# A change to a kernel

A Trainium2 kernel in raw Bass. Each change is traced through the code before it is run; then its result is given, and at the end why.

## The inputs

From the reference program:

~~~python
D_MODEL = 1024
BATCH = 1
SEQ = 512
DEPTH = 1
ATTN_HEAD_DIM = 64
ATTN_WIDTH = D_MODEL // 2
ATTN_HEADS = ATTN_WIDTH // ATTN_HEAD_DIM
GLA_HEADS = 4
GLA_VAL_WIDTH = D_MODEL // 2
GLA_KEY_WIDTH = GLA_VAL_WIDTH // 2
GLA_DK = GLA_KEY_WIDTH // GLA_HEADS
GLA_DV = GLA_VAL_WIDTH // GLA_HEADS
GLA_GATE_RANK = 16
GLA_TAU = 16.0
GLA_CHUNK = 64
MIX_WIDTH = ATTN_WIDTH + GLA_VAL_WIDTH
IN_SPLITS = (ATTN_WIDTH, ATTN_WIDTH, ATTN_WIDTH,
             GLA_KEY_WIDTH, GLA_KEY_WIDTH, GLA_VAL_WIDTH, GLA_VAL_WIDTH, 2 * GLA_GATE_RANK)
IN_WIDTH = sum(IN_SPLITS)
DILATED_BRANCHES = ((128, 1), (512, 4), (2048, 16))
HALF_SPAN = 64
T5_BUCKETS = 32
T5_MAX_DISTANCE = 1024
NEG_INF = -1e30
N_EXPERTS = 32
TOP_K = 4
D_FF = D_MODEL
SWIGLU_LIMIT = 7.0
SWIGLU_ALPHA = 1.702
MOE_BLOCK = 128
NORM_EPS = 1e-5
kernel_name = "hybrid_dilated_attn_gla_moe_encoder"
_drawn_inputs = setup_inputs
def setup_inputs(seed: int = 0) -> dict:
    key = jax.random.key(seed)
    ks = jax.random.split(key, 20)
    f32 = jnp.float32
    nrm = lambda k, shape, s: jax.random.normal(k, shape, f32) * s
    return {
        "x": nrm(ks[0], (BATCH, SEQ, D_MODEL), 1.0),
        "norm1_g": 1.0 + nrm(ks[1], (DEPTH, D_MODEL), 0.02),
        "w_in": nrm(ks[2], (DEPTH, D_MODEL, IN_WIDTH), D_MODEL ** -0.5),
        "rel_bias": nrm(ks[3], (T5_BUCKETS, ATTN_HEADS), 0.5),
        "gla_wg_fwd": nrm(ks[4], (DEPTH, GLA_GATE_RANK, GLA_KEY_WIDTH), GLA_GATE_RANK ** -0.5),
        "gla_bg_fwd": nrm(ks[5], (DEPTH, GLA_KEY_WIDTH), 0.1),
        "gla_wg_bwd": nrm(ks[6], (DEPTH, GLA_GATE_RANK, GLA_KEY_WIDTH), GLA_GATE_RANK ** -0.5),
        "gla_bg_bwd": nrm(ks[7], (DEPTH, GLA_KEY_WIDTH), 0.1),
        "gla_norm_g": 1.0 + nrm(ks[8], (DEPTH, GLA_VAL_WIDTH), 0.02),
        "w_out": nrm(ks[9], (DEPTH, MIX_WIDTH, D_MODEL), MIX_WIDTH ** -0.5),
        "norm2_g": 1.0 + nrm(ks[10], (DEPTH, D_MODEL), 0.02),
        "router_w": nrm(ks[11], (DEPTH, D_MODEL, N_EXPERTS), D_MODEL ** -0.5),
        "router_b": nrm(ks[12], (DEPTH, N_EXPERTS), 0.01),
        "moe_w1": nrm(ks[13], (DEPTH, N_EXPERTS, D_MODEL, 2 * D_FF), D_MODEL ** -0.5),
        "moe_b1": nrm(ks[14], (DEPTH, N_EXPERTS, 2 * D_FF), 0.01),
        "moe_w2": nrm(ks[15], (DEPTH, N_EXPERTS, D_FF, D_MODEL), D_FF ** -0.5),
        "moe_b2": nrm(ks[16], (DEPTH, N_EXPERTS, D_MODEL), 0.01),
        "final_g": 1.0 + nrm(ks[17], (D_MODEL,), 0.02),
    }
def setup_inputs(seed=0):
    import zlib
    import numpy as np
    out = dict(_drawn_inputs(seed))
    spreads = {}
    factors = {'moe_b1': 8.0, 'moe_b2': 8.0, 'final_g': 2.874}
    for name, (base, spread) in spreads.items():
        noise = np.random.default_rng([zlib.crc32(name.encode()), seed]).standard_normal(out[name].shape)
        drawn = base * np.exp(spread * noise) if base else spread * noise
        out[name] = __import__('jax').numpy.asarray(drawn.astype(out[name].dtype))
    for name, factor in factors.items():
        out[name] = (out[name] * factor).astype(out[name].dtype)
    return out
~~~

## The kernel

This version passes the check below. Parts that the changes do not touch are left out, as marked.

~~~python
from contextlib import ExitStack
import numpy as np
import concourse.bass as bass
from concourse import mybir
F32 = mybir.dt.float32
I32 = mybir.dt.int32
U32 = mybir.dt.uint32
ALU = mybir.AluOpType
ACT = mybir.ActivationFunctionType
AX = mybir.AxisListType
P = 128
D, SEQ = 1024, 512
NT, NK = SEQ // P, D // P
HA, DH = 8, 64
HG, DK, DV = 4, 64, 128
CH = 64
NCH = SEQ // CH
RANK, TAU = 16, 16.0
IN_W = 3104
OFF_AQ, OFF_AK, OFF_AV, OFF_GQK, OFF_GV, OFF_GO, OFF_GZ = 0, 512, 1024, 1536, 2048, 2560, 3072
EPS = 1e-5
E, TOPK, FF = 32, 4, 1024
NF = FF // P
LIMIT, ALPHA = 7.0, 1.702
SLOTS = 96
MAXB = E + SEQ * TOPK // SLOTS
COLS = MAXB + 2
GR = 32
NG = SLOTS // GR
NJ = P // GR
THR = (SEQ - 1) // SLOTS
PAD = 4096
NEG = -1e30
REL = 1024
TW = SEQ + 3 * P
CI, CU, CO, CIO, CTH = 0, 128, 256, 384, 480
NCF = CTH + THR
CSEL = 0
CTK = CSEL + NG * P
CJ = CTK + NT * TOPK
NCL = CJ + 1
V1, V2, VB, VG, NV = 0, 8, 16, 20, 24
def shape_constants():
# ... lines 44 to 50 left out
    for g in range(NG):
        cl[:, CSEL + g * P:CSEL + (g + 1) * P] = p[:, None] == GR * g + p[None, :] % GR
    cl[:, CTK:CTK + NT * TOPK] = np.repeat(P * np.arange(NT), TOPK)[None, :] + p[:, None] - PAD
    cl[:, CJ] = NJ * PAD + p // GR
    s, c = np.arange(P)[:, None], np.arange(P)[None, :]
    same = s // CH == c // CH
    ci = np.zeros((P, 2 * P), np.int32)
# ... lines 58 to 70 left out
def pre_jobs():
# ... lines 72 to 77 left out
    jobs += [(("kst", i), "a") for i in range(4)]
    jobs += [(("ds", i, par), "v") for i in range(4) for par in ((1, 0) if i < 2 else (0, 1))]
    for t in range(NT):
        jobs += [(("at", t, par), "v") for par in range(2)]
# ... lines 82 to 103 left out
def encoder_block(nc, x, norm1_g, norm2_g, bg_f, bg_b, gla_g, w_in, rel_bias, wg_f, wg_b, w_out, router_w, router_b,
                  w1, b1, w2, b2, final_g, const_f, const_late, const_i, const_rel, out):
    ctx = ExitStack()
    def sem(name):
        return ctx.enter_context(nc.semaphore(name))
    ARENA = 24832
    FIXED = 28350
    arena = ctx.enter_context(nc.sbuf_tensor("arena", [P, ARENA], F32))
    fixed = ctx.enter_context(nc.sbuf_tensor("fixed", [P, FIXED], F32))
    def view(buf, at, *shape, parts=P, dt=F32):
        n = int(np.prod(shape))
        a = buf[0:parts, at:at + n]
        if dt is not F32:
            a = a.bitcast(dt)
        if len(shape) == 2:
            a = a.rearrange("p (a b) -> p a b", a=shape[0])
        if len(shape) == 3:
            a = a.rearrange("p (a b c) -> p a b c", a=shape[0], b=shape[1])
        if len(shape) == 4:
            a = a.rearrange("p (a b c d) -> p a b c d", a=shape[0], b=shape[1], c=shape[2])
        return a
    R = [4096 * i for i in range(7)]
# ... lines 126 to 131 left out
    KD, KS = view(arena, R[2], 4, 512), view(arena, R[2] + 2048, 4, 512)
    ST = view(arena, R[0], 4, NCH, DV)
    KN = view(arena, R[1], 4, NT, P)
    AB = view(arena, R[3], 4, 512)
    OS = view(arena, R[3] + 2048, NT, 512)
    WO = view(arena, R[4], NK, D)
# ... lines 138 to 140 left out
    def take(n):
        nonlocal at
        at += n
        return at - n
# ... lines 145 to 147 left out
    X = view(fixed, o_x, NT, D)
    NTt = view(fixed, o_nt, NK, SEQ)
    MIX = view(fixed, o_nt, NK, SEQ)
    XN = view(fixed, o_qk, NT, D)
    QK = view(fixed, o_qk, NK, SEQ)
    AV = view(fixed, o_av, NT, 512)
    SG = view(fixed, o_av, NT, 512)
    GQ, GK = view(fixed, o_gqk, 2, SEQ), view(fixed, o_gqk + 1024, 2, SEQ)
    GV, GO = view(fixed, o_gv, NT, 512), view(fixed, o_go, NT, 512)
    ZT = view(fixed, o_zt, SEQ, parts=32)
    LP = [view(fixed, o_gqk, NT, SEQ), view(fixed, o_gv, NT, SEQ)]
    PT = view(fixed, o_go, NT, NT, P)
    RELF = view(fixed, o_go, REL, parts=HA)
    OH = view(fixed, o_gv, REL, parts=33)
    TB = view(fixed, o_t, 4, TW)
    AO = view(fixed, o_a, NT, 512)
    HN = view(fixed, o_qk, NT, D)
    HT = view(fixed, o_gqk, 2, NK, P)
    OHT = view(fixed, o_gqk + 3584, NT, TOPK, E)
    OHV = view(fixed, o_nt + 512, NT, TOPK, E)
    MSEL = view(fixed, o_gqk + 4096, NT, E)
    RK = view(fixed, o_nt + 1152, NT, E)
    LG = view(fixed, o_gqk + 4224, NT, E)
    MX = view(fixed, o_gqk + 4352, NT, 8)
    IX = view(fixed, o_gqk + 4384, NT, 8, dt=U32)
    IXF = view(fixed, o_gqk + 4416, NT, 8)
    GT = view(fixed, o_nt + 1504, NT, TOPK)
    RA, SA, OV, CA = (view(fixed, o_nt + 1520 + 16 * i, NT * TOPK) for i in range(4))
    OVC = view(fixed, o_nt + 1584, NT * TOPK, THR)
    CMP = view(fixed, o_nt + 1664, E, THR)
    NB = view(fixed, o_nt + 1824, E)
    BE = view(fixed, o_nt + 1856, E)
    BS = view(fixed, o_nt + 1888, E)
    EF = view(fixed, o_nt + 1920, MAXB, parts=1)
    g4 = view(fixed, o_nt + 1984, NT, 1)
    EC = view(fixed, o_nt + 2048, MAXB, E, parts=1)
    GM = view(fixed, o_nt + 3800, NT, E)
    ONS = view(fixed, o_gqk + 2048, NT * TOPK, SLOTS)
    ONC = view(fixed, o_av, 2, NT * TOPK, COLS)
    T96 = view(fixed, o_av + 1760, 2, COLS, parts=SLOTS)
    XG = view(fixed, o_qk, D, parts=SLOTS)
    XT = view(fixed, o_qk + 1024, NK, SLOTS)
    HB = view(fixed, o_nt, NG, 2 * FF // NJ)
    SGM = view(fixed, o_nt + 1536, NG, FF // NJ)
    ACTV = view(fixed, o_nt + 2304, NG, FF // NJ)
    ATT = view(fixed, o_gqk, NG, 2, NJ, GR)
    YN = view(fixed, o_gqk + 768, NG, D // NJ)
    o_l = o_t + 2304
    CL = view(fixed, o_l, NCL)
    SID = view(fixed, o_l + NCL, NG, COLS, dt=I32)
    GAT = view(fixed, o_l + NCL + NG * COLS, NG, COLS)
    TOK = view(fixed, o_l + NCL + 2 * NG * COLS, COLS, parts=SLOTS, dt=I32)
    B1T = view(fixed, o_t, 2 * FF // NJ)
    B1Q = view(fixed, o_t + 512, 2 * FF // NJ)
    FG = view(fixed, o_a, D)
    CF = view(fixed, take(NCF), NCF)
    CIt = view(fixed, take(2 * P), 2 * P, dt=I32)
    VT = view(fixed, take(NV), NV)
    GI = view(fixed, take(1), 1, parts=SLOTS, dt=I32)
    SI = view(fixed, take(NG), NG, dt=I32)
    GTC = view(fixed, take(NG), NG)
    GMT = view(fixed, o_a + 1024, SEQ, parts=E)
    B2R = view(fixed, o_t + 1024, D, parts=E)
    EG = view(fixed, take(32), 4, NCH)
# ... lines 212 to 216 left out
    EMAP = view(fixed, take(64), 64, parts=1, dt=I32)
    RB = view(fixed, take(E), E)
    held = view(fixed, take(3 + NG), 3 + NG)
    RWs = view(fixed, o_t + 2048, NK, E)
    assert at <= FIXED, at
    VRW = view(fixed, o_zt, P, parts=NV)
    RX = view(fixed, o_zt + 128, HA, parts=33)
    WGt = view(fixed, o_t + 3 * FF, 2, 256, parts=32)
    JUNK = view(fixed, o_a, D)
    SCM = view(fixed, o_a, 512)
# ... lines 227 to 229 left out
    bank = [ctx.enter_context(nc.psum_tensor(f"bank{i}", [P, 512], F32)) for i in range(8)]
    rel_d = nc.dram_tensor("rel_d", [HA, REL], F32)
    hn_d = nc.dram_tensor("hn_d", [SEQ, D], F32)
    sum_d = nc.dram_tensor("sum_d", [SEQ * NJ, D // NJ], F32)
# ... lines 234 to 242 left out
    def bank_of(name):
        return bank[index[name] % 8]
    def wait_empty(eng, *names):
        most = {}
        for n in names:
            j = index[n]
            most[jobs[j][1]] = max(most.get(jobs[j][1], 0), emptied[j])
        for e, v in most.items():
            eng.wait_ge(bank_empty[e], v)
    def wait_full(eng, name):
        eng.wait_ge(bank_full, index[name] + 1)
# ... lines 254 to 271 left out
    s_exg, s_exr = sem("top_logits_ready"), sem("top_exp_ready")
    s_tabr = sem("table_ready")
    s_acc0 = sem("residual_stored")
    s_emap = sem("expert_map_ready")
    s_w1 = [sem(f"w1_slot{k}_loaded") for k in range(NK)]
    s_w2 = [sem(f"w2_slot{k}_loaded") for k in range(NF // 2)]
    s_used = sem("weight_slot_used")
    s_idx, s_gath, s_yst = sem("indices_copied"), sem("tokens_gathered"), sem("y_added")
    s_xtp, s_xt = sem("x_transposed"), sem("xt_ready")
    s_b1 = sem("b1_loaded")
    s_b1p, s_b1z = sem("b1_spread"), sem("b1_buffer_zero")
# ... lines 283 to 289 left out
    PE_PER_BLOCK = NK + NF // 2
    LATE = 3
    STEPS = 9
# ... lines 293 to 295 left out
    def _(sp):
# ... lines 297 to 311 left out
        sp.wait_ge(s_b1z, 1)
        sp.dma_start(B1Q[::GR, :], b1[0, :].rearrange("(j n) -> j n", j=NJ)).then_inc(s_b1, 16)
        sp.dma_start(B2R, b2).then_inc(s_b2, 16)
        wait_full(sp, ("wo", NT - 1, 1))
# ... lines 316 to 320 left out
        with sp.Fori(1, blocks) as g:
            e = sp.value_load(EMAP[0:1, bass.ds(g, 1)], min_val=0, max_val=E - 1)
            sp.wait_ge(s_b1p, g)
            sp.dma_start(B1Q[::GR, :], b1[bass.ds(e, 1), :].rearrange("e (j n) -> (e j) n", j=NJ)).then_inc(s_b1, 16)
            for k in range(NK):
                sp.wait_ge(s_used, PE_PER_BLOCK * g - PE_PER_BLOCK + k + 1)
                sp.dma_start(W1[:, k, :],
                             w1[bass.ds(e, 1), k * P:(k + 1) * P, :].rearrange("e p n -> (e p) n")
                             ).then_inc(s_w1[k], 16)
            for f in range(NF // 2):
                sp.wait_ge(s_used, PE_PER_BLOCK * g - PE_PER_BLOCK + NK + f + 1)
                sp.dma_start(W2[:, 2 * f:2 * f + 2, :],
                             w2[bass.ds(e, 1), 2 * f * P:(2 * f + 2) * P, :].rearrange("e (a p) n -> p (e a) n", p=P)
                             ).then_inc(s_w2[f], 16)
        nb = sp.value_load(EMAP[0:1, MAXB:MAXB + 1], min_val=E, max_val=MAXB)
        sp.wait_ge(s_b1p, nb)
        sp.dma_start(B1Q[::GR, :], b1[0, :].rearrange("(j n) -> j n", j=NJ)).then_inc(s_b1, 16)
        sp.wait_ge(s_yst, 48 * nb)
        rows = sum_d.ap().rearrange("(t p j) n -> t p (j n)", p=P, j=NJ)
        for t in range(NT):
            sp.dma_start(X[:, t, :], rows[t]).then_inc(s_yl[t], 16)
# ... lines 342 to 346 left out
    def _(pe):
        done = [0]
        def begin(name):
            j = index[name]
            assert j == done[0], (name, jobs[done[0]])
            done[0] += 1
            if j >= 8:
                pe.wait_ge(bank_empty[jobs[j - 8][1]], emptied[j - 8])
            return bank[j % 8]
        def full(ins):
            ins.then_inc(bank_full, 1)
# ... lines 358 to 374 left out
        def features(name, w, c):
            b = begin(name)
            for k in range(NK):
                m = pe.matmul(b[:, :], w[:, k, c * P:(c + 1) * P], NTt[:, k, :], start=k == 0, stop=k == NK - 1)
            full(m)
        def tokens(name, w, t):
            b = begin(name)
            for k in range(NK):
                m = pe.matmul(b[:, :], NTt[:, k, t * P:(t + 1) * P], w[:, k, :], start=k == 0, stop=k == NK - 1)
            full(m)
# ... lines 385 to 414 left out
        for i in range(4):
            wait_empty(pe, ("kst", i))
            for par in ((1, 0) if i < 2 else (0, 1)):
                b = begin(("ds", i, par))
                r = slice(CH * par, CH * par + CH)
                for t in range(NT):
                    for hh in range(2):
# ... lines 422 to 426 left out
        def scores(t):
            for par in range(2):
                b = begin(("at", t, par))
                r = slice(DK * par, DK * par + DK)
                for fc in range(2):
                    for d in range(2):
                        i = 2 * d + fc
                        n = 2 * fc + d
                        m = pe.matmul(b[:, n * P:(n + 1) * P], KD[r, i, t * P:(t + 1) * P],
                                      QD[r, i, t * P:(t + 1) * P], start=True, stop=True)
                full(m)
        def gla_out(t):
            wait_empty(pe, ("at", t, 1))
            if t == 0:
                wait_empty(pe, ("ds", 3, 1))
            for par in range(2):
                b = begin(("o", t, par))
                r = slice(DK * par, DK * par + DK)
                for fc in range(2):
                    col = slice(fc * DV, (fc + 1) * DV)
                    h = 2 * fc + par
                    for d in range(2):
                        slot = 2 * fc + d
                        m = pe.matmul(b[:, col], AB[:, 2 * (t % 2) + par, slot * P:(slot + 1) * P],
                                      GV[:, t, h * DV:(h + 1) * DV], start=d == 0, stop=False, skip_group_check=True)
                    parts = [(d, half) for d in range(2) for half in range(2)
                             if (d, 2 * t + half) not in ((0, 0), (1, NCH - 1))]
                    for q, (d, half) in enumerate(parts):
                        i, n = 2 * d + fc, 2 * t + half
                        m = pe.matmul(b[CH * half:CH * half + CH, col], QD[r, i, n * CH:(n + 1) * CH],
                                      ST[r, i, n, :], start=False, stop=q == len(parts) - 1, skip_group_check=True)
                full(m)
        for t in range(NT):
# ... lines 460 to 463 left out
        for i in range(HA + 2):
            if i < HA:
                r = slice(DH * (i % 2), DH * (i % 2) + DH)
                for t in range(NT):
                    b = begin(("s", i, t))
# ... lines 469 to 552 left out
        for g in range(NG):
            m = pe.matmul(b[:, g * 2 * COLS:(g + 1) * 2 * COLS], CL[0:SLOTS, CSEL + g * P:CSEL + (g + 1) * P],
                          T96, start=True, stop=True)
        full(m)
        assert done[0] == len(jobs)
        def x_transposes(n):
            pe.wait_ge(s_gath, n)
            for q in range(2):
                for c in range(4):
                    k = 4 * q + c
                    m = pe.transpose(bank[6 + q][:, c * SLOTS:(c + 1) * SLOTS], XG[:, k * P:(k + 1) * P],
                                     ident[0:SLOTS, 0:SLOTS])
                m.then_inc(s_xtp, 1)
        def hidden(r, k):
            for j in range(NJ):
                m = pe.matmul(bank[r][GR * j:GR * (j + 1), :], XT[:, k, GR * r:GR * (r + 1)],
                              W1[:, k, 512 * j:512 * (j + 1)], start=k == 0, stop=k == NK - 1)
            return m
        def product(r, f2):
            for c in range(2):
                for j in range(NJ):
                    m = pe.matmul(bank[3 + r // 2][GR * j:GR * (j + 1), 256 * (r % 2):256 * (r % 2 + 1)],
                                  ATT[:, r, c, f2, :], W2[:, 2 * f2 + c, 256 * j:256 * (j + 1)],
                                  start=f2 == 0 and c == 0 and r != 1, stop=f2 == NF // 2 - 1 and c == 1,
                                  skip_group_check=True)
            return m
# ... lines 579 to 597 left out
            def act_transposes(r):
                pe.wait_ge(s_act, NG * g + r + 1)
                for c in range(2):
                    m = pe.transpose(bank[r][:, c * P:(c + 1) * P], ACTV[:, r, c * P:(c + 1) * P], ident)
                m.then_inc(s_atp, 1)
            act_transposes(0)
            x_transposes(16 * g + 32)
            pe.wait_ge(s_at, NG * g + 1)
            for f2 in range(2):
                pe.wait_ge(s_w2[f2], 16 * g + 16)
                product(0, f2)
            act_transposes(1)
            pe.wait_ge(s_w2[2], 16 * g + 16)
            product(0, 2)
            pe.wait_ge(s_at, NG * g + 2)
            for f2 in range(3):
                product(1, f2)
            pe.wait_ge(s_w2[3], 16 * g + 16)
            product(0, 3)
            act_transposes(2)
            product(1, 3).then_inc(s_yf, 1)
            pe.wait_ge(s_at, NG * g + 3)
            for f2 in range(4):
                product(2, f2).then_inc(s_used, 1)
        nb = pe.value_load(EMAP[0:1, MAXB:MAXB + 1], min_val=E, max_val=MAXB)
        pe.wait_ge(s_yn, NG * nb)
        pe.wait_ge(s_xt, 2 * nb + 2)
        pe.wait_ge(s_b2, 16)
        for t in range(NT):
            for n in range(2):
                pe.matmul(bank[2 * t + n][:, :], GMT[:, t * P:(t + 1) * P], B2R[:, n * 512:(n + 1) * 512],
                          start=True, stop=True).then_inc(s_gb, 1)
    @block.gpsimd
    def _(pool):
        pool.memset(held, 0.0)
        pool.memset(RX, 1.0).then_inc(s_ms, 1)
        pool.memset(WGt, 0.0).then_inc(s_ms, 1)
        pool.wait_ge(s_ms, 2)
        pool.dma_start(RX[0:E, :], rel_bias).then_inc(s_rel, 16)
        pool.dma_start(WGt[0:RANK, 0, :], wg_f).then_inc(s_wg, 16)
        pool.dma_start(WGt[RANK:2 * RANK, 1, :], wg_b).then_inc(s_wg, 16)
        pool.wait_ge(s_sq, NT)
        pool.memset(AO[:, 0:2, :], 1.0).then_inc(s_ms, 1)
        pool.wait_ge(s_ms, 3)
        pool.memset(AO[:, 0, bass.ds(0, NCH, CH)], 0.0).then_inc(s_ms, 1)
        pool.memset(AO[:, 1, bass.ds(CH - 1, NCH, CH)], 0.0).then_inc(s_ms, 1)
        wait_full(pool, ("aqk", 3))
        pool.memset(AB, 0.0).then_inc(s_zero, 1)
        def hold(n):
            pool.tensor_tensor(held[:, 2 + n:3 + n], held[:, 0:1], held[:, 1:2], ALU.add)
        wait_empty(pool, ("s", HA - 1, NT - 1))
        pool.memset(B1Q, 0.0).then_inc(s_b1z, 1)
        last_token, last_row = (pool.to_reg(n - 1) for n in (SEQ, SEQ * NJ))
        pool.wait_ge(s_hst, 16)
        wait_full(pool, ("hT", NT - 1, 1))
        pool.memset(XG, 0.0).then_inc(s_idx, 1)
        pool.wait_ge(s_tabr, 1)
        pool.tensor_copy(GI, TOK[:, 0:1]).then_inc(s_idx, 1)
        pool.wait_ge(s_idx, 2)
        pool.indirect_dma_start(out=XG, out_offset=None, in_=hn_d.ap(),
                                in_offset=bass.IndirectOffsetOnAxis(GI, 0),
                                bounds_check=last_token, oob_is_err=False).then_inc(s_gath, 16)
        pool.wait_ge(s_tabr, 2)
        pool.wait_ge(s_acc0, 16)
        blocks = pool.value_load(EMAP[0:1, MAXB:MAXB + 1], min_val=E, max_val=MAXB)
        with pool.Fori(0, blocks) as g:
            pool.wait_ge(s_gath, 16 * g + 16)
            pool.wait_ge(s_xtp, 2 * g + 2)
            pool.tensor_copy(GI, TOK[:, bass.ds(g + 1, 1)]).then_inc(s_idx, 1)
            pool.wait_ge(s_idx, 2 * g + 3)
            hold(NG)
            pool.indirect_dma_start(out=XG, out_offset=None, in_=hn_d.ap(),
                                    in_offset=bass.IndirectOffsetOnAxis(GI, 0),
                                    bounds_check=last_token, oob_is_err=False).then_inc(s_gath, 16)
            pool.tensor_copy(SI, SID[:, :, bass.ds(g, 1)].rearrange("p a b -> p (a b)")).then_inc(s_idx, 1)
            pool.wait_ge(s_idx, 2 * g + 4)
            for r in range(NG):
                pool.wait_ge(s_yn, NG * g + r + 1)
                hold(r)
                pool.indirect_dma_start(out=sum_d.ap(), out_offset=bass.IndirectOffsetOnAxis(SI[:, r:r + 1], 0),
                                        in_=YN[:, r, :], in_offset=None, bounds_check=last_row, oob_is_err=False,
                                        compute_op=ALU.add).then_inc(s_yst, 16)
            pool.wait_ge(s_yst, 48 * g + 48)
    @block.scalar
    def _(act):
        chain = [0]
        def link(ins):
            chain[0] += 1
            ins.then_inc(ch_a, 1)
            act.wait_ge(ch_a, chain[0])
        def emptied_by(ins):
            ins.then_inc(bank_empty["a"], 1)
        def plain(name, dst, scale=1.0):
            wait_full(act, name)
            emptied_by(act.activation(dst, bank_of(name)[:, :], ACT.Copy, scale=scale))
        act.dma_start(CIt, const_i).then_inc(s_const, 16)
        act.dma_start(OH, const_rel).then_inc(s_oh, 16)
        act.wait_ge(s_x, 16)
        for t in range(NT):
            if t:
                act.wait_ge(s_sq, t)
            act.activation(JUNK, X[:, t, :], ACT.Square, accum_out=st4[:, t:t + 1]).then_inc(s_sq, 1)
        act.wait_ge(s_var, 1)
        act.activation(st4, st4, ACT.Sqrt).then_inc(s_sd, 1)
        wait_full(act, ("rel", 1))
        emptied_by(act.activation(RELF[:, 512:1024], bank_of(("rel", 1))[0:HA, :], ACT.Copy))
        wait_empty(act, ("rel", 0), ("rel", 1))
        act.dma_start(rel_d.ap(), RELF).then_inc(s_relst, 16)
        wait_empty(act, ("vec",))
        for k in range(1, NK, 2):
            plain(("nT", k), NTt[:, k, :], VT[:, V1 + k:V1 + k + 1])
        for c in range(4):
            plain(("gqk", c), (GQ if c < 2 else GK)[:, c % 2, :], 0.125 if c < 2 else 1.0)
        for i in range(4):
            wait_empty(act, ("gate", i))
            link(act.activation(gT_[:, i, :], gA[:, i, :], ACT.Abs))
            link(act.activation(gT_[:, i, :], gT_[:, i, :], ACT.Exp, scale=-1.0))
            act.activation(gT_[:, i, :], gT_[:, i, :], ACT.Ln, bias=1.0).then_inc(s_ln, 1)
        wait_full(act, ("rel", 1))
        act.wait_ge(s_relst, 16)
        wait_full(act, ("gate", 3))
        for h in range(4):
            act.dma_start(TB[:, h, :], bass.AP(rel_d, h * REL, [[1, P], [1, TW]])).then_inc(s_tb[h], 16)
        for t in range(NT):
            plain(("gv", t), GV[:, t, :])
        for t in range(NT):
            plain(("go", t), GO[:, t, :])
        wait_empty(act, ("go", NT - 1))
        for t in range(NT):
            act.activation(SG[:, t, :], GO[:, t, :], ACT.Exp, scale=-1.0).then_inc(s_sge, 1)
        for i in range(4):
            act.wait_ge(s_b, i + 1)
            act.wait_ge(s_gd, i + 1)
            first = 0 if i >= 2 else CH - 1
            act.activation(EG[:, i, :], gB[:, i, bass.ds(first, NCH, CH)], ACT.Exp, scale=1.0 / TAU).then_inc(s_ex, 1)
            act.activation(QD[:, i, :], gB[:, i, :], ACT.Exp, scale=1.0 / TAU).then_inc(s_ex, 1)
            act.activation(KD[:, i, :], gB[:, i, :], ACT.Exp, scale=-1.0 / TAU).then_inc(s_ex, 1)
# ... lines 735 to 750 left out
        def probs(h):
            act.wait_ge(s_neg, h + 1)
            if h >= 2:
                wait_empty(act, ("pt", h - 2, NT - 1))
            for t in range(NT):
                act.activation(LP[h % 2][:, t, :], LP[h % 2][:, t, :], ACT.Exp, bias=mx4[:, h % 2, t:t + 1],
                               accum_out=den4[:, h % 4, t:t + 1]).then_inc(s_p, 1)
            if h < 4:
                act.dma_start(TB[:, h, :], bass.AP(rel_d, (h + 4) * REL, [[1, P], [1, TW]])
                              ).then_inc(s_tb[h], 16)
        for i in range(HA + 2):
            if i == 0:
                for h in range(HG):
                    plain(("gT", h), MIX[:, 4 + h, :], VT[:, VG + h:VG + h + 1])
            if i < HA:
                probs(i)
            if 1 <= i <= HA:
                h = i - 1
                for t in (1, 3):
                    wait_full(act, ("pt", h, t))
                    emptied_by(act.activation(PT[:, t, :, :], bank_of(("pt", h, t))[:, :].rearrange("p (a b) -> p a b", b=P), ACT.Copy))
        for c in (1, 3):
            plain(("aT", c), MIX[:, c, :])
        wait_full(act, ("s", HA - 1, NT - 1))
        act.wait_ge(s_neg, HA)
        act.dma_start(RWs, router_w.rearrange("(k p) e -> p k e", p=P)).then_inc(s_rw, 16)
        act.dma_start(CL, const_late).then_inc(s_rw, 16)
        act.dma_start(RB, bass.AP(router_b.tensor, 0, [[0, P], [1, E]])).then_inc(s_rw, 16)
        def transposed(t):
            wait_full(act, ("hT", t, 1))
            emptied_by(act.activation(HT[:, t % 2, 4:8, :],
                                      bank_of(("hT", t, 1))[:, :].rearrange("p (a b) -> p a b", b=P), ACT.Copy))
        wait_full(act, ("aT", 3))
        for t in range(NT):
            wait_empty(act, ("wo", t, 1))
            act.activation(JUNK, X[:, t, :], ACT.Square, accum_out=st4[:, t:t + 1]).then_inc(s_sq, 1)
            act.wait_ge(s_var, 3 + t)
            act.activation(st4[:, t:t + 1], st4[:, t:t + 1], ACT.Sqrt).then_inc(s_sd, 1)
            if t:
                transposed(t - 1)
        transposed(NT - 1)
        act.wait_ge(s_xn, 2 * NT)
        act.dma_start(hn_d.ap().rearrange("(t p) d -> p t d", p=P), HN).then_inc(s_hst, 16)
        act.dma_start(sum_d.ap().rearrange("(t p j) n -> p t (j n)", p=P, j=NJ), X).then_inc(s_acc0, 16)
        act.wait_ge(s_exg, 1)
        act.activation(GT, GT, ACT.Exp).then_inc(s_exr, 1)
        wait_full(act, ("gmT",))
        emptied_by(act.activation(GMT, bank_of(("gmT",))[0:E, :], ACT.Copy))
        act.dma_start(FG, bass.AP(final_g.tensor, 0, [[0, P], [1, D]])).then_inc(s_fg, 16)
        act.wait_ge(s_emap, 1)
        blocks = act.value_load(EMAP[0:1, MAXB:MAXB + 1], min_val=E, max_val=MAXB)
        with act.Fori(0, blocks) as g:
            def sigmoid(r):
                act.wait_ge(s_gi, NG * g + r + 1)
                act.activation(SGM[:, r, :], HB[:, r, 0:512:2], ACT.Sigmoid, scale=ALPHA).then_inc(s_sig, 1)
            def transposed_act(r):
                act.wait_ge(s_atp, NG * g + r + 1)
                act.activation(ATT[:, r, :, :, :].rearrange("p c j t -> p (c j t)"),
                               bank[r][:, 0:256], ACT.Copy).then_inc(s_at, 1)
            sigmoid(0)
            sigmoid(1)
            transposed_act(0)
            sigmoid(2)
            transposed_act(1)
            transposed_act(2)
            act.wait_ge(s_idx, 2 * g + 3)
            act.wait_ge(s_gc, g + 1)
            for r in range(NG):
                if r < 2:
                    act.wait_ge(s_yf, g + 1)
                else:
                    act.wait_ge(s_used, PE_PER_BLOCK * g + PE_PER_BLOCK)
                act.activation(YN[:, r, :], bank[3 + r // 2][:, 256 * (r % 2):256 * (r % 2 + 1)], ACT.Copy,
                               scale=GTC[:, r:r + 1]).then_inc(s_yn, 1)
        for t in range(NT):
            act.wait_ge(s_acc, t + 1)
            act.activation(HB[:, 0:2, :].rearrange("p a b -> p (a b)"), X[:, t, :], ACT.Square,
                           accum_out=st4[:, t:t + 1]).then_inc(s_sq, 1)
            act.wait_ge(s_var, 7 + t)
            act.activation(st4[:, t:t + 1], st4[:, t:t + 1], ACT.Sqrt).then_inc(s_sd, 1)
    @block.vector
    def _(v):
        chain = [0]
        def link(ins):
            chain[0] += 1
            ins.then_inc(ch_v, 1)
            v.wait_ge(ch_v, chain[0])
        def emptied_by(ins):
            ins.then_inc(bank_empty["v"], 1)
        def chunks(a):
            return a.rearrange("p (n c) -> p n c", c=CH)
        def bcast(a, n):
            return a.unsqueeze(len(a.shape)).to_broadcast([*a.shape, n])
        def inv_root(stat, n, nth, k):
            v.tensor_scalar(stat, stat, 1.0 / k, EPS, ALU.mult, ALU.add).then_inc(s_var, 1)
            v.wait_ge(s_sd, nth)
            link(v.reciprocal(stat, stat))
        v.wait_ge(s_const, 32)
        wait_full(v, ("vec",))
        emptied_by(v.tensor_copy(VT, bank_of(("vec",))[:, 0:NV]))
        wait_full(v, ("rel", 0))
        emptied_by(v.tensor_copy(RELF[:, 0:512], bank_of(("rel", 0))[0:HA, :]))
        v.wait_ge(s_sq, NT)
        inv_root(st4, NT, 1, D)
        for t in range(NT):
            v.tensor_scalar(XN[:, t, :], X[:, t, :], st4[:, t:t + 1], None, ALU.mult).then_inc(s_xn, 1)
        wait_empty(v, ("vec",))
        for k in range(0, NK, 2):
            wait_full(v, ("nT", k))
            emptied_by(v.tensor_scalar(NTt[:, k, :], bank_of(("nT", k))[:, :], VT[:, V1 + k:V1 + k + 1], None, ALU.mult))
        wait_full(v, ("gz",))
        emptied_by(v.tensor_copy(ZT, bank_of(("gz",))[0:32, :]))
        for i in range(4):
            wait_full(v, ("gate", i))
            emptied_by(v.tensor_scalar(gA[:, i, :], bank_of(("gate", i))[:, :], VT[:, VB + i:VB + i + 1], None,
                                       ALU.add))
        v.wait_ge(s_ms, 5)
        wait_full(v, ("go", NT - 1))
        for i in range(4):
            v.wait_ge(s_ln, i + 1)
            link(v.scalar_tensor_tensor(gA[:, i, :], gA[:, i, :], 0.0, gT_[:, i, :], ALU.min, ALU.subtract))
            rev = slice(None, None, -1 if i >= 2 else 1)
            v.tensor_tensor_scan(gB[:, i, rev], AO[:, i // 2, rev], gA[:, i, rev], 0.0,
                                 ALU.mult, ALU.add).then_inc(s_b, 1)
            v.wait_ge(s_b, i + 1)
            first = 0 if i >= 2 else CH - 1
            v.tensor_tensor(chunks(KS[:, i, :]), bcast(gB[:, i, bass.ds(first, NCH, CH)], CH), chunks(gB[:, i, :]),
                            ALU.subtract).then_inc(s_gd, 1)
        for t in range(NT):
            v.wait_ge(s_sge, t + 1)
            link(v.tensor_scalar(SG[:, t, :], SG[:, t, :], 1.0, None, ALU.add))
            link(v.reciprocal(SG[:, t, :], SG[:, t, :]))
            v.tensor_tensor(GO[:, t, :], GO[:, t, :], SG[:, t, :], ALU.mult).then_inc(s_sgd, 1)
        wait_empty(v, ("gqk", 3))
        for i in range(4):
            v.wait_ge(s_ex, 4 * i + 4)
            v.tensor_tensor(KS[:, i, :], KS[:, i, :], GK[:, i % 2, :], ALU.mult).then_inc(s_k, 1)
            v.tensor_tensor(KD[:, i, :], KD[:, i, :], GK[:, i % 2, :], ALU.mult).then_inc(ch_v, 1)
            v.tensor_tensor(QD[:, i, :], QD[:, i, :], GQ[:, i % 2, :], ALU.mult).then_inc(ch_v, 1)
            chain[0] += 2
        v.wait_ge(ch_v, chain[0])
        for i in range(4):
            back = i >= 2
            wait_full(v, ("ds", i, 1 if back else 0))
            v.wait_ge(s_ex, 4 * i + 4)
            order = range(NCH - 1, 0, -1) if back else range(NCH - 1)
            for q, n in enumerate(order):
                add = bank_of(("ds", i, n % 2))[:, (n // 2) * DV:(n // 2 + 1) * DV]
                to = n - 1 if back else n + 1
                if q == 0:
                    ins = v.tensor_copy(ST[:, i, to, :], add)
                else:
                    ins = v.scalar_tensor_tensor(ST[:, i, to, :], ST[:, i, n, :], EG[:, i, n:n + 1], add,
                                                 ALU.mult, ALU.add)
                if q < NCH - 3:
                    link(ins)
                else:
                    emptied_by(ins)
                    wait_empty(v, ("ds", i, n % 2))
        mask = CIt[:, 0:2 * P].rearrange("p (d c) -> p d c", d=2)
        v.wait_ge(s_zero, 1)
# ... lines 912 to 923 left out
        for t in range(NT):
            wait_empty(v, ("o", t, 1))
            link(v.tensor_tensor(AO[:, 2, :], OS[:, t, :], OS[:, t, :], ALU.mult))
            link(v.tensor_reduce(st16[:, t, :], AO[:, 2, :].rearrange("p (h e) -> p h e", h=HG), AX.X, ALU.add))
        inv_root(st16, 16, 2, DV)
        for t in range(NT):
            o3 = OS[:, t, :].rearrange("p (h e) -> p h e", h=HG)
            link(v.tensor_tensor(o3, o3, bcast(st16[:, t, :], DV), ALU.mult))
            v.tensor_tensor(OS[:, t, :], OS[:, t, :], GO[:, t, :], ALU.mult).then_inc(s_os, 1)
        for i in range(HA + 2):
            if i < HA:
# ... lines 935 to 944 left out
                wait_empty(v, ("s", h, NT - 1))
                v.tensor_scalar(mx4[:, h % 2, :], mx4[:, h % 2, :], -1.0, None, ALU.mult).then_inc(s_neg, 1)
            if i >= 2:
                h = i - 2
# ... lines 949 to 951 left out
                emptied_by(v.tensor_tensor(AO[:, :, h * DH:(h + 1) * DH],
                                           bank_of(("pv", h))[:, 0:NT * DH].rearrange("p (t e) -> p t e", t=NT),
                                           bcast(rden[:, h % 2, :], DH), ALU.mult))
            if 1 <= i <= HA:
                h = i - 1
# ... lines 957 to 963 left out
        for k in range(NK):
            ins = v.tensor_scalar(RWs[:, k, :], RWs[:, k, :], VT[:, V2 + k:V2 + k + 1], None, ALU.mult)
        ins.then_inc(s_rw2, 1)
        io = CF[:, CIO:CIO + E]
        def top4(t):
            wait_full(v, ("lg", t))
            emptied_by(v.tensor_tensor(LG[:, t, :], bank_of(("lg", t))[:, 0:E], RB, ALU.add))
            wait_empty(v, ("lg", t))
            link(v.max(MX[:, t, :], LG[:, t, :]))
            link(v.max_index(IX[:, t, :], MX[:, t, :], LG[:, t, :]))
            link(v.tensor_copy(IXF[:, t, :], IX[:, t, :]))
            link(v.tensor_tensor(OHT[:, t, :, :], bcast(IXF[:, t, 0:TOPK], E),
                                 io.unsqueeze(1).to_broadcast([P, TOPK, E]), ALU.is_equal))
            v.tensor_reduce(MSEL[:, t, :], OHT[:, t, :, :].rearrange("p k e -> p e k"), AX.X, ALU.add).then_inc(s_dt, 1)
        for t in range(NT + 2):
            if t < NT:
# ... lines 980 to 985 left out
                inv_root(st4[:, t:t + 1], 1, 3 + t, D)
                v.tensor_scalar(HN[:, t, :], X[:, t, :], st4[:, t:t + 1], None, ALU.mult).then_inc(s_xn, 1)
            if t >= 2:
                top4(t - 2)
            if 1 <= t <= NT:
                wait_full(v, ("hT", t - 1, 0))
                emptied_by(v.tensor_copy(HT[:, (t - 1) % 2, 0:4, :],
                                         bank_of(("hT", t - 1, 0))[:, :].rearrange("p (a b) -> p a b", b=P)))
        v.tensor_tensor(GT, MX[:, :, 0:TOPK], MX[:, :, 0:1].to_broadcast([P, NT, TOPK]), ALU.subtract).then_inc(s_exg, 1)
        wait_full(v, ("total",))
        cnt = bank_of(("total",))[:, 0:E]
        thr = CF[:, CTH:CTH + THR].unsqueeze(1)
        emptied_by(v.tensor_tensor(CMP, bcast(cnt, THR), thr.to_broadcast([P, E, THR]), ALU.is_gt))
        wait_empty(v, ("total",))
        link(v.tensor_reduce(NB, CMP, AX.X, ALU.add))
        link(v.tensor_scalar(NB, NB, 1.0, None, ALU.add))
        link(v.tensor_tensor_scan(BE, ones[:, 0:E], NB, 0.0, ALU.mult, ALU.add))
        link(v.tensor_tensor(BS, BE, NB, ALU.subtract))
        wait_full(v, ("rank",))
        emptied_by(v.tensor_copy(RK, bank_of(("rank",))[:, 0:NT * E].rearrange("p (t e) -> p t e", t=NT)))
        wait_empty(v, ("rank",))
        def chosen(dst, by_expert):
            link(v.tensor_tensor(OHV, OHT, by_expert, ALU.mult))
            link(v.tensor_reduce(dst.rearrange("p (t k) -> p t k", t=NT), OHV, AX.X, ALU.add))
        chosen(RA, RK.unsqueeze(2).to_broadcast([P, NT, TOPK, E]))
        link(v.tensor_tensor(OVC, bcast(RA, THR), thr.to_broadcast([P, NT * TOPK, THR]), ALU.is_ge))
        link(v.tensor_reduce(OV, OVC, AX.X, ALU.add))
        link(v.scalar_tensor_tensor(SA, OV, -float(SLOTS), RA, ALU.mult, ALU.add))
        slots = CF[:, CIO:CIO + SLOTS].unsqueeze(1).to_broadcast([P, NT * TOPK, SLOTS])
        v.tensor_tensor(ONS, bcast(SA, SLOTS), slots, ALU.is_equal).then_inc(s_ons, 1)
        chosen(CA, BS.unsqueeze(1).unsqueeze(1).to_broadcast([P, NT, TOPK, E]))
        link(v.tensor_tensor(CA, CA, OV, ALU.add))
        v.wait_ge(s_exr, 1)
        link(v.tensor_reduce(g4[:, :, 0], GT, AX.X, ALU.add))
        link(v.reciprocal(g4[:, :, 0], g4[:, :, 0]))
        link(v.tensor_tensor(GT, GT, g4[:, :, 0:1].to_broadcast([P, NT, TOPK]), ALU.mult))
        cols = CF[:, CIO:CIO + COLS].unsqueeze(1).to_broadcast([P, NT * TOPK, COLS])
        link(v.tensor_tensor(ONC[:, 0, :, :], bcast(CA, COLS), cols, ALU.is_equal))
        v.tensor_tensor(ONC[:, 1, :, :], ONC[:, 0, :, :], bcast(GT.rearrange("p t k -> p (t k)"), COLS),
                        ALU.mult).then_inc(s_onc, 1)
        v.wait_ge(s_onc, 1)
        v.tensor_tensor(ONC[:, 0, :, :], ONC[:, 0, :, :], bcast(CL[:, CTK:CTK + NT * TOPK], COLS),
                        ALU.mult).then_inc(s_onc, 1)
        link(v.tensor_tensor(OHV, OHT, bcast(GT, E), ALU.mult))
        v.tensor_reduce(GM, OHV.rearrange("p t k e -> p t e k"), AX.X, ALU.add).then_inc(s_gm, 1)
        ends = BE[0:1, :].unsqueeze(1).to_broadcast([1, MAXB, E])
        link(v.tensor_tensor(EC, ends, bcast(CF[0:1, CIO:CIO + MAXB], E), ALU.is_le))
        link(v.tensor_reduce(EF, EC, AX.X, ALU.add))
        link(v.tensor_scalar(EF, EF, float(E - 1), None, ALU.min))
        link(v.tensor_copy(EMAP[:, 0:MAXB], EF))
        v.tensor_copy(EMAP[:, MAXB:MAXB + 1], BE[0:1, E - 1:E]).then_inc(s_emap, 1)
        wait_full(v, ("tab",))
        emptied_by(v.tensor_copy(T96, bank_of(("tab",))[0:SLOTS, 0:2 * COLS].rearrange("p (a b) -> p a b", a=2)))
        wait_empty(v, ("tab",))
        v.tensor_scalar(TOK, T96[:, 0, :], float(PAD), None, ALU.add).then_inc(s_tabr, 1)
        wait_full(v, ("rep",))
        rep_ = bank_of(("rep",))[:, 0:NG * 2 * COLS].rearrange("p (g a b) -> p g a b", g=NG, a=2)
        link(v.tensor_scalar(SID, rep_[:, :, 0, :], float(NJ), CL[:, CJ:CJ + 1], ALU.mult, ALU.add))
        emptied_by(v.tensor_copy(GAT, rep_[:, :, 1, :]))
        wait_empty(v, ("rep",))
        v.memset(held[:, 0:1], 0.0).then_inc(s_tabr, 1)
        def gain(q):
            return bcast(VT[:, V2 + 4 * q:V2 + 4 * q + 4], SLOTS)
        def four(b):
            return b[:, 0:4 * SLOTS].rearrange("p (a b) -> p a b", a=4)
        def next_tokens(base, n):
            v.wait_ge(s_b1, n)
            for q in range(2):
                v.wait_ge(s_xtp, base + q + 1)
                v.tensor_tensor(XT[:, 4 * q:4 * q + 4, :], four(bank[6 + q]), gain(q), ALU.mult).then_inc(s_xt, 1)
            v.stream_shuffle(B1T, B1Q, [0] * GR).then_inc(s_b1p, 1)
        v.wait_ge(s_b1z, 1)
        next_tokens(0, 16)
        blocks = v.value_load(EMAP[0:1, MAXB:MAXB + 1], min_val=E, max_val=MAXB)
        before = chain[0]
        with v.Fori(0, blocks) as g:
            steps = [0]
            def step(ins):
                steps[0] += 1
                ins.then_inc(ch_v, 1)
                v.wait_ge(ch_v, STEPS * g + before + steps[0])
            v.wait_ge(s_xt, 2 * g + 2)
            v.wait_ge(s_b1p, g + 1)
            def clamp(r):
                if r < NG - 1:
                    v.wait_ge(s_hf, 2 * g + r + 1)
                else:
                    v.wait_ge(s_used, PE_PER_BLOCK * g + NK)
                z = HB[:, r, :]
                glu, lin = z[:, 0:512:2], z[:, 1:512:2]
                step(v.tensor_tensor(z, bank[r][:, :], B1T, ALU.add))
                v.tensor_scalar(glu, glu, LIMIT, None, ALU.min).then_inc(s_gi, 1)
                step(v.tensor_scalar(lin, lin, LIMIT, -LIMIT, ALU.min, ALU.max))
                v.wait_ge(s_gi, NG * g + r + 1)
                step(v.scalar_tensor_tensor(lin, lin, 1.0, glu, ALU.add, ALU.mult))
            def swiglu(r):
                v.wait_ge(s_sig, NG * g + r + 1)
                v.tensor_tensor(ACTV[:, r, :], HB[:, r, 1:512:2], SGM[:, r, :], ALU.mult).then_inc(s_act, 1)
            for r in range(NG):
                clamp(r)
                swiglu(r)
                if r == 0:
                    v.tensor_copy(GTC, GAT[:, :, bass.ds(g, 1)].rearrange("p a b -> p (a b)")).then_inc(s_gc, 1)
            next_tokens(2 * g + 2, 16 * g + 32)
            assert steps[0] == STEPS
        sums = [0]
        def final_step(ins):
            sums[0] += 1
            ins.then_inc(s_sum, 1)
            v.wait_ge(s_sum, sums[0])
        def add_rows(t):
            v.wait_ge(s_yl[t], 16)
            for n in range(2):
                half = X[:, t, 512 * n:512 * (n + 1)]
                v.wait_ge(s_gb, 2 * t + n + 1)
                ins = v.tensor_tensor(half, bank[2 * t + n][:, :], half, ALU.add)
            ins.then_inc(s_acc, 1)
        def final_norm(t):
            v.wait_ge(s_sq, 2 * NT + t + 1)
            st = st4[:, t:t + 1]
            v.tensor_scalar(st, st, 1.0 / D, EPS, ALU.mult, ALU.add).then_inc(s_var, 1)
            v.wait_ge(s_sd, 7 + t)
            final_step(v.reciprocal(st, st))
            v.scalar_tensor_tensor(X[:, t, :], X[:, t, :], st, FG, ALU.mult, ALU.mult).then_inc(s_fin, 1)
        v.wait_ge(s_fg, 16)
        for t in range(NT):
# ... lines 1112 to 1116 left out
def kernel(**inputs):
# ... lines 1118 to 1130 left out
    }
    nc = bacc.Bacc("TRN2", target_bir_lowering=False, num_devices=1)
    args = [nc.dram_tensor(f"in_{n}", v.shape, mybir.dt.from_np(v.dtype), kind="ExternalInput").ap()
            for n, v in arrays.items()]
    args.append(nc.dram_tensor("out_y", (SEQ, D), F32, kind="ExternalOutput").ap())
# ... lines 1136 to 1139 left out
~~~

## The check

Each version is built for the chip and then run in the instruction-level simulator with its race detector on. The run must end, and the outputs must be finite and agree with the reference within bounds. A version can fail by a data race, a semaphore race, a deadlock, NaN or inf, wrong values, a read of memory that it has not written, or a refusal by the build. The simulator fills memory that was never written with NaN and refuses most reads of bytes that still belong to an earlier tile.

## Change 1, to the kernel above

~~~diff
--- before.py
+++ after.py
@@ -652,25 +652,25 @@
         wait_full(pool, ("hT", NT - 1, 1))
         pool.memset(XG, 0.0).then_inc(s_idx, 1)
         pool.wait_ge(s_tabr, 1)
-        pool.tensor_copy(GI, TOK[:, 0:1]).then_inc(s_idx, 1)
-        pool.wait_ge(s_idx, 2)
-        pool.indirect_dma_start(out=XG, out_offset=None, in_=hn_d.ap(),
-                                in_offset=bass.IndirectOffsetOnAxis(GI, 0),
-                                bounds_check=last_token, oob_is_err=False).then_inc(s_gath, 16)
+        def gather(column, copied):
+            pool.tensor_copy(GI, TOK[:, column]).then_inc(s_idx, 1)
+            pool.wait_ge(s_idx, copied)
+            hold(NG)
+            pool.indirect_dma_start(out=XG, out_offset=None, in_=hn_d.ap(),
+                                    in_offset=bass.IndirectOffsetOnAxis(GI, 0),
+                                    bounds_check=last_token, oob_is_err=False).then_inc(s_gath, 16)
+        gather(slice(0, 1), 2)
+        pool.wait_ge(s_xtp, 2)
+        gather(slice(1, 2), 3)
         pool.wait_ge(s_tabr, 2)
         pool.wait_ge(s_acc0, 16)
         blocks = pool.value_load(EMAP[0:1, MAXB:MAXB + 1], min_val=E, max_val=MAXB)
         with pool.Fori(0, blocks) as g:
-            pool.wait_ge(s_gath, 16 * g + 16)
-            pool.wait_ge(s_xtp, 2 * g + 2)
-            pool.tensor_copy(GI, TOK[:, bass.ds(g + 1, 1)]).then_inc(s_idx, 1)
-            pool.wait_ge(s_idx, 2 * g + 3)
-            hold(NG)
-            pool.indirect_dma_start(out=XG, out_offset=None, in_=hn_d.ap(),
-                                    in_offset=bass.IndirectOffsetOnAxis(GI, 0),
-                                    bounds_check=last_token, oob_is_err=False).then_inc(s_gath, 16)
+            pool.wait_ge(s_gath, 16 * g + 32)
+            pool.wait_ge(s_xtp, 2 * g + 4)
+            gather(bass.ds(g + 2, 1), 2 * g + 4)
             pool.tensor_copy(SI, SID[:, :, bass.ds(g, 1)].rearrange("p a b -> p (a b)")).then_inc(s_idx, 1)
-            pool.wait_ge(s_idx, 2 * g + 4)
+            pool.wait_ge(s_idx, 2 * g + 5)
             for r in range(NG):
                 pool.wait_ge(s_yn, NG * g + r + 1)
                 hold(r)
@@ -813,7 +813,7 @@
             sigmoid(2)
             transposed_act(1)
             transposed_act(2)
-            act.wait_ge(s_idx, 2 * g + 3)
+            act.wait_ge(s_idx, 2 * g + 4)
             act.wait_ge(s_gc, g + 1)
             for r in range(NG):
                 if r < 2:
~~~

### Trace

1. The diff, hunk by hunk.
   - Pool preamble: a helper `gather(column, copied)` wraps the `GI` copy, the `s_idx` wait, `hold(NG)` and the indirect DMA into `XG`. The first gather thereby gains a `hold(NG)`, which touches `held` columns 0, 1 and 5.
   - Pool preamble: a second gather, column 1, is added after `s_xtp` 2. Both gathers stand before the waits on `s_tabr` 2 and `s_acc0`.
   - Pool loop: the waits become `s_gath` 16g+32 and `s_xtp` 2g+4, the column becomes g+2, and the `s_idx` targets become 2g+4 and 2g+5.
   - Scalar loop: the `s_idx` wait goes from 2g+3 to 2g+4.

2. Does column g+2 stay inside `TOK`? `MAXB` = 32 + 2048 // 96 = 32 + 21 = 53, so `COLS` = 55 and the columns are 0 to 54. Trip 0 reads column 2, trip 20 column 22. With 53 blocks the last trip is g = 52 and reads column 54. All of `TOK` is written by `v.tensor_scalar(TOK, T96[:, 0, :], float(PAD), ...)`, which increments `s_tabr` to 1, and Pool waits for that first. A column that no block owns sums to 0 and becomes 4096, above `last_token` = 511, so its rows are skipped. The index is in bounds.

3. The `s_idx` counts. `memset(XG)` gives 1, the first copy 2 (wait 2), the second copy 3 (wait 3). Trip 0: the gather's copy gives 4 (wait 2·0+4 = 4), the `SI` copy 5 (wait 5). Trip 1 gives 6 and 7. Trip 52 gives 108 and 109, against 2·52+4 = 108 and 2·52+5 = 109. The counts agree.

4. Does ScalarE's new wait still protect `YN`? In trip g it waits for 2g+4. After trip g-1 the count is 2(g-1)+5 = 2g+3, so 2g+4 needs the copy of trip g. That copy follows `pool.wait_ge(s_yst, 48 * g + 48)` of trip g-1, which is 48g. For g = 1 the wait is 6, reached only after `s_yst` 48. The earlier scatters have landed before `YN` is overwritten; the old 2g+3 would have been too weak, and the hunk accounts for that.

5. Is `GI` or `XG` rewritten too early? The second copy into `GI` follows `pool.wait_ge(s_xtp, 2)`. In `x_transposes` the PE first does `pe.wait_ge(s_gath, n)`, then transposes and increments `s_xtp` twice. The call with n = 16 lies before the loop, in a part left out; the printed in-loop call is `x_transposes(16 * g + 32)`, and `s_xtp` values 1 and 2 are consumed by `next_tokens(0, 16)`. Reaching 2 therefore implies that the first gather landed and that `XG` was read. In trip g, `s_gath` 16g+32 and `s_xtp` 2g+4 do the same for the gather of column g+1: trip 0 waits 32 and 4, trip 52 waits 864 and 108. `XG` and `GI` are ordered.

6. Can the waits form a cycle? In trip 0 the PE needs `s_gath` 32, which the preamble's second gather supplies. Pool's trip 0 needs `s_xtp` 4, from the PE's `x_transposes(32)`, which stands before the products and before ScalarE's `YN` copies. ScalarE's `s_idx` 4 follows from Pool's copy. At trip g the PE needs the gather of column g+1, issued in Pool's trip g-1 after `s_xtp` 2g+2, which the PE raises in its trip g-1. The chain always runs backwards in g. The last gather, column blocks+1, has no consumer; `XG` is not touched in the printed tail. No cycle appears in the printed lines.

7. The new `hold(NG)` in the preamble. It issues
   `pool.tensor_tensor(held[:, 2 + n:3 + n], held[:, 0:1], held[:, 1:2], ALU.add)`
   with n = 3, so it writes column 5 of a 6-column buffer and reads columns 0 and 1. Shape and engine are legal: GpSimd, SBUF only. Initialisation is `pool.memset(held, 0.0)` at the top of the same queue, followed by Pool waits on `s_ms`, whose later increments come after it, so the values are not uninitialised.

8. Does anyone else write `held`? Yes, VectorE does, after `("rep",)` is emptied:
   `v.memset(held[:, 0:1], 0.0).then_inc(s_tabr, 1)`.
   This is the second increment of `s_tabr`. In the old code every `hold` came after `pool.wait_ge(s_tabr, 2)`, so the write to column 0 preceded every read of it. Now two `hold(NG)` calls stand before that wait.

9. Is the first `hold` ordered against that memset by another path? Before it Pool waits for `s_tabr` 1 and then for its own `s_idx` 2. `s_tabr` 1 comes from the `TOK` instruction. After it VectorE waits for `wait_full(v, ("rep",))`, computes `SID`, copies `GAT`, waits for the bank to be emptied and issues the memset. The `rep` matmuls read `CL` and `T96`. None of the VectorE waits between `TOK` and the memset names `s_idx`, `s_gath` or anything that Pool raises after the `hold`. So the memset is not after the read. The read is not after the memset either, since `s_tabr` 2 is awaited only later. Both may run together on column 0, on all 128 partitions.

10. The second `hold`, after `s_xtp` 2 and `s_idx` 3. The printed `x_transposes` awaits `s_gath`, not `s_tabr`, and the PE issues it after the `rep` matmuls. VectorE's memset comes after `rep` is full, plus two instructions. Whether an omitted PE wait puts the transposes after the emptying of bank `rep` cannot be told; even that would cover `GAT`'s copy and not the memset, which is issued after it. This read is unordered on the printed lines as well. The Trainium skill says that engines run in parallel and meet only through semaphores, so nothing implicit helps.

11. Could equal values excuse it? Both sides hold 0.0, so numbers would not change, but the check reports unordered accesses to the same bytes, not differing values. `hold` has no increment that VectorE could have awaited.

12. Weighing. Columns, counts, `YN` protection and the gather chain close. The fault is the read of `held[:, 0:1]` by the preamble's `hold(NG)` against VectorE's memset of the same column, with no order in either direction. It is met before the block loop begins and does not depend on routing. The forecast is a data race report, with values otherwise right.

Verdict before the run: it fails with a data race (chance of passing: 5 in 100).

### Result

The version failed with a data race.

~~~text
RaceCondition: Single-core race (core 0)
WRITE(fixed) without proper synchronization with prior op READ(fixed) which is Pool instruction #19, but this WRITE is only synchronized with Pool instructions through #14.
Prior Instruction I-1772 :  PL TensorTensor wait:S[indices_copied]>=2 out=[dt.float32@fixed_set+27581:[[28350, 128], [1, 1]]] in=[dt.float32@fixed_set+27576:[[28350, 128], [1, 1]], dt.float32@fixed_set+27577:[[28350, 128], [1, 1]]] op=AluOpType.add 
Current Instruction I-2799 : DVE Memset wait:S[bank_empty_v]>=105 out=[dt.float32@fixed_set+27576:[[28350, 128], [1, 1]]] mode=Const constant=0  update:S[table_ready]++1
~~~

## Trying a fix

Step 9 names this fault: I-1772, the preamble's `hold(NG)`, reads 27576 (`held` column 0), and I-2799, VectorE's marker memset, writes it, ordered only through Pool #14. The marker needs a column that no `hold` touches before `s_tabr` 2; column 2 serves both early holds.

~~~diff
--- before.py
+++ after.py
@@ -1044,5 +1044,5 @@
         emptied_by(v.tensor_copy(GAT, rep_[:, :, 1, :]))
         wait_empty(v, ("rep",))
-        v.memset(held[:, 0:1], 0.0).then_inc(s_tabr, 1)
+        v.memset(held[:, 2:3], 0.0).then_inc(s_tabr, 1)
         def gain(q):
             return bcast(VT[:, V2 + 4 * q:V2 + 4 * q + 4], SLOTS)
~~~

Both preamble holds touch columns 0, 1 and 5. Column 2 is written only by Pool's initial memset, already ordered before the marker, and by `hold(0)` in the loop, after `s_tabr` 2. No semaphore count or allocation changes, and `held` keeps zeros. The remaining risk is a fault hidden behind this race: the extra last gather has no printed waiter, and the left-out PE waits cannot be checked. Steps 3 to 6 make passing likely. Chance of passing: 88 in 100.

The patched version passed the check.

The run confirms that no race is left in the simulated run; the patched version was not run on a chip. The patch cures the fault: the marker and the two early holds no longer share a byte, and no wait is added. It gives up no gather and no overlap. Columns 3 and 4 would do as well, since `hold(1)` and `hold(2)` first write them after `s_tabr` 2.

## Why change 1 failed

The rule comes from the message: a write must be synchronized with prior reads of the same bytes. Before the change `pool.wait_ge(s_tabr, 2)`, raised by the marker memset itself, put every printed `hold` after it.

On a chip the printed code shows no harm. Column 0 already holds 0.0 from `pool.memset(held, 0.0)`, the memset writes 0.0 again, and only `hold` reads `held`.

The trace in hindsight. Step 8 found the second writer of `held` and the wait that used to order it; step 9 decided the case by showing that no semaphore orders the pair in either direction.

The recount holds: 53 blocks at most, 55 columns, `s_idx` 108 and 109, `s_gath` 864 and `s_xtp` 108 on trip 52. The patched version keeps the new gathers and waits, so the doubts of steps 2 to 6 are settled for the inputs that were simulated; the number of blocks in that run is not printed.

Steps 5, 6 and 10 lean on PE lines left out. The second `hold` of step 10 is not named by the message, so its race is likely, not shown by a run; in the patched version neither early `hold` touches the column that the marker writes.

To carry over. When an instruction is hoisted above a semaphore wait, list every buffer it touches, dummy operands included. For each, check whether the instruction that raises that semaphore, or an earlier one that the wait also ordered, touches the same bytes. Where at least one of the two writes, something else must still order them.
